# A change to a kernel

A Trainium2 kernel in Tile. Each change is traced through the code before it is run; then its result is given, and at the end why.

## The inputs

From the reference program:

~~~python
D_MODEL = 1024
BATCH = 1
SEQ = 1024
DEPTH = 1
GRID_W = 64
CTX_LEN = 256
HEAD_DIM = 64
NA_HEADS = 8
NA_WIDTH = NA_HEADS * HEAD_DIM
NA_WIN_H = 8
NA_WIN_W = 16
HY_WIDTH = D_MODEL // 2
HY_ORDER = 2
HY_SHORT = 3
HY_EMB = 33
HY_BANDS = (HY_EMB - 1) // 2
HY_FFN = 64
HY_FAST_DECAY = 0.3
HY_SLOW_DECAY = 1.5
HY_TARGET = 1e-2
HY_FILTER_SCALE = 0.008
HY_PROJ = (HY_ORDER + 1) * HY_WIDTH
FFN_HIDDEN = -(-(8 * D_MODEL) // (3 * 256)) * 256
N_MOD = 6
ROPE_THETA = 10000.0
RMS_EPS = 1e-6
NEG_INF = -1e30
IN_SPLITS = (NA_WIDTH, 2 * NA_WIDTH, 3 * NA_WIDTH, 3 * NA_WIDTH + HY_WIDTH,
             3 * NA_WIDTH + 2 * HY_WIDTH, 3 * NA_WIDTH + HY_PROJ, 3 * NA_WIDTH + HY_PROJ + D_MODEL)
IN_WIDTH = 3 * NA_WIDTH + HY_PROJ + 2 * D_MODEL
kernel_name = 'hybrid_na_hyena_dit_block'
_drawn_inputs = setup_inputs
def setup_inputs(seed: int = 0) -> dict:
    key = jax.random.key(seed)
    ks = jax.random.split(key, 32)
    f32 = jnp.float32
    def nrm(k, shape, scale):
        return jax.random.normal(k, shape, f32) * scale
    return {
        'x': nrm(ks[0], (BATCH, SEQ, D_MODEL), 1.0),
        'c': nrm(ks[1], (BATCH, D_MODEL), 1.0),
        'ctx': nrm(ks[2], (BATCH, CTX_LEN, D_MODEL), 1.0),
        'c_ctx': nrm(ks[3], (D_MODEL,), 1.0),
        'w_ada': nrm(ks[4], (DEPTH, D_MODEL, N_MOD * D_MODEL), D_MODEL ** -0.5),
        'b_ada': nrm(ks[5], (DEPTH, N_MOD * D_MODEL), 0.02),
        'norm1_g': 1.0 + nrm(ks[6], (DEPTH, D_MODEL), 0.02),
        'norm2_g': 1.0 + nrm(ks[7], (DEPTH, D_MODEL), 0.02),
        'w_in': nrm(ks[8], (DEPTH, D_MODEL, IN_WIDTH), D_MODEL ** -0.5),
        'na_rpb': nrm(ks[9], (DEPTH, NA_HEADS, 2 * NA_WIN_H - 1, 2 * NA_WIN_W - 1), 0.1),
        'hy_conv_w': nrm(ks[10], (DEPTH, HY_SHORT, HY_PROJ), HY_SHORT ** -0.5),
        'hy_conv_b': nrm(ks[11], (DEPTH, HY_PROJ), 0.02),
        'hy_ffn_w1': nrm(ks[12], (DEPTH, HY_EMB, HY_FFN), HY_EMB ** -0.5),
        'hy_ffn_b1': nrm(ks[13], (DEPTH, HY_FFN), 0.1),
        'hy_ffn_w2': nrm(ks[14], (DEPTH, HY_FFN, HY_FFN), HY_FFN ** -0.5),
        'hy_ffn_b2': nrm(ks[15], (DEPTH, HY_FFN), 0.1),
        'hy_sin_freq': 1.0 + nrm(ks[16], (DEPTH, HY_FFN), 0.05),
        'hy_ffn_w3': nrm(ks[17], (DEPTH, HY_FFN, 2 * HY_ORDER * HY_WIDTH), HY_FILTER_SCALE),
        'hy_bias': nrm(ks[18], (DEPTH, HY_ORDER, HY_WIDTH), 0.2),
        'w_na_o': nrm(ks[19], (DEPTH, NA_WIDTH, D_MODEL), NA_WIDTH ** -0.5),
        'w_hy_o': nrm(ks[20], (DEPTH, HY_WIDTH, D_MODEL), HY_WIDTH ** -0.5),
        'w_out': nrm(ks[21], (DEPTH, D_MODEL, D_MODEL), D_MODEL ** -0.5),
        'ffn_w1': nrm(ks[22], (DEPTH, D_MODEL, FFN_HIDDEN), D_MODEL ** -0.5),
        'ffn_w3': nrm(ks[23], (DEPTH, D_MODEL, FFN_HIDDEN), D_MODEL ** -0.5),
        'ffn_w2': nrm(ks[24], (DEPTH, FFN_HIDDEN, D_MODEL), FFN_HIDDEN ** -0.5),
        'final_g': 1.0 + nrm(ks[25], (D_MODEL,), 0.02),
    }
def setup_inputs(seed=0):
    import zlib
    import numpy as np
    out = dict(_drawn_inputs(seed))
    spreads = {}
    factors = {'norm1_g': 3.081, 'norm2_g': 6.051, 'na_rpb': 8.0, 'final_g': 2.835}
    for name, (base, spread) in spreads.items():
        noise = np.random.default_rng([zlib.crc32(name.encode()), seed]).standard_normal(out[name].shape)
        drawn = base * np.exp(spread * noise) if base else spread * noise
        out[name] = __import__('jax').numpy.asarray(drawn.astype(out[name].dtype))
    for name, factor in factors.items():
        out[name] = (out[name] * factor).astype(out[name].dtype)
    return out
~~~

## The kernel

This version passes the check below. Parts that the changes do not touch are left out, as marked.

~~~python
import math
from contextlib import ExitStack
import numpy as np
import concourse.bass as bass
import concourse.tile as tile
from concourse import mybir
from concourse.masks import make_identity
F32 = mybir.dt.float32
F32R = mybir.dt.float32r
AF = mybir.ActivationFunctionType
ALU = mybir.AluOpType
AX = mybir.AxisListType
PSUM = bass.MemoryType.PSUM
DRAM = bass.MemoryType.DRAM
P = 128
D = 1024
T = 1024
TC = 256
# ... lines 19 to 36 left out
def _constants():
# ... lines 38 to 43 left out
    for ci, ks in enumerate(CLASSES):
        for j, kk in enumerate(ks):
            th = TWO_PI * np.mod(n1 * (16 * k1 + kk + 0.5), 2048.0) / 2048.0
# ... lines 47 to 50 left out
            inv[ci, :, j, 0], inv[ci, :, j, 1], inv[ci, :, j, 2] = c.T, -s.T, s.T
    out["dft_f"], out["dft_i"] = fwd, inv
    L = T
# ... lines 54 to 59 left out
    out["feat"] = np.ascontiguousarray(np.concatenate([z.T, z[rev].T], 0))
    lo, hi = math.log(1e-2) / 1.5, math.log(1e-2) / 0.3
    deltas = np.abs(np.linspace(lo, hi, 512, dtype=f32))
    tr = t[rev].copy()
    tr[0] = 1000.0
    out["rates"] = np.ascontiguousarray(deltas.reshape(2, 1, 256))
    out["times"] = np.ascontiguousarray(-np.stack([t, tr], -1).reshape(8, P, 2).transpose(1, 0, 2))
    tok = np.arange(T)
    rows, cols = (tok // 64).astype(f32), (tok % 64).astype(f32)
    invf = (f32(10000.0) ** (-np.arange(16, dtype=f32) / f32(16))).astype(f32)
    cs, sn = np.zeros((P, T), f32), np.zeros((P, T), f32)
    for p in range(P):
        d = p % 64
        ang = ((rows if d < 32 else cols) * invf[d % 16]).astype(f32).astype(np.float64)
        cs[p] = np.cos(ang)
        sn[p] = np.sin(ang) * (-1.0 if d % 32 < 16 else 1.0)
    out["rope"] = np.stack([cs, sn])
    return out
def _layout(i):
    A = lambda n: np.asarray(i[n])
    C = np.ascontiguousarray
    out = {}
    out["x"] = C(A("x")[0])
# ... lines 83 to 88 stand in the diff
    out["w_in"] = C(A("w_in")[0].reshape(8, P, 40, P).transpose(2, 1, 0, 3)).reshape(40, P, D)
    rp = np.zeros((8, RPB_LEN), np.float32)
    rp[:, RPB_FRONT:RPB_FRONT + 480].reshape(8, 15, 32)[:, :, :31] = A("na_rpb")[0]
    win = np.full((8, 2, 4, P, 12, 32), NEG, np.float32)
    for rb in range(2):
        for cb in range(4):
            for q in range(P):
                r, c = q // 16, q % 16
                k0 = min(max(8 * rb + r - 4, 0), 8) - 4 * rb
                c0 = min(max(16 * cb + c - 8, 0), 48) - CBASE[cb]
                at = RPB_FRONT - 32 * r - c + 32 * (7, 3)[rb] + COFF[cb]
                grid = rp[:, at:at + 384].reshape(8, 12, 32)
                win[:, rb, cb, q, k0:k0 + 8, c0:c0 + 16] = grid[:, k0:k0 + 8, c0:c0 + 16]
    out["rpb"] = win.reshape(8, 2, 4, P, 384)
    out["cw"] = C(np.concatenate([A("hy_conv_w")[0], A("hy_conv_b")[0][None]], 0).reshape(4, 12, P).transpose(2, 1, 0))
    mlp = np.zeros((P, 2 * P + 3), np.float32)
    for j in range(2):
        r = slice(64 * j, 64 * j + 64)
        mlp[33 * j:33 * j + 33, r] = A("hy_ffn_w1")[0]
        mlp[r, P + 64 * j:P + 64 * j + 64] = A("hy_ffn_w2")[0]
        for n, k in enumerate(("hy_ffn_b1", "hy_ffn_b2", "hy_sin_freq")):
            mlp[r, 2 * P + n] = A(k)[0]
    out["mlp"] = mlp
    out["fw3"] = C(A("hy_ffn_w3")[0].reshape(64, 2, D).transpose(1, 0, 2)).reshape(P, D)
    out["hbias"] = C(A("hy_bias")[0].reshape(1, 2, 2, 256))
    for n, s in (("w_na_o", "wna"), ("w_hy_o", "why")):
        out[s] = C(A(n)[0].reshape(4, P, 8, P).transpose(2, 1, 0, 3)).reshape(8, P, 512)
    out["wout"] = C(A("w_out")[0].reshape(8, P, D))
    for n, s in (("ffn_w1", "w1"), ("ffn_w3", "w3")):
        out[s] = C(A(n)[0].reshape(8, P, NH, P).transpose(2, 1, 0, 3)).reshape(NH, P, D)
    out["w2"] = C(A("ffn_w2")[0].reshape(NH, P, D))
    out["fg"] = C(A("final_g")[None])
    return out
def _merged(*gens):
    live = [[g, n, 0] for g, n in gens]
    while live:
        live.sort(key=lambda e: (e[2] + 0.5) / e[1])
        e = live[0]
        try:
            n = next(e[0])
        except StopIteration:
            live.remove(e)
            continue
        n = 1 if n is None else n
        e[2] += n
        yield n
def _merge(*gens):
    for _ in _merged(*gens):
        pass
class Block:
    def __init__(self, tc, a, out, dump=None):
# ... lines 140 to 148 stand in the diff
    def split(self, hi, lo, src):
        self.nc.scalar.copy(hi, src)
        self.nc.vector.tensor_sub(lo, src, hi.bitcast(F32))
    def weights(self, pool, src, n=D, tag="w"):
        nc = self.nc
        raw = pool.tile([P, D], F32, tag=tag + "r", name=tag + "r")[:, :n]
        nc.sync.dma_start(raw, src)
        hi = pool.tile([P, D], F32R, tag=tag + "h", name=tag + "h")[:, :n]
# ... lines 157 to 162 stand in the diff
        n = 3 * nk
        i = 0
        for k in range(nk):
            for ww, xx in ((wl, xh), (wh, xl), (wh, xh)):
                mm = nc.tensor.matmul(ps, ww[:, k * P:(k + 1) * P], xx[:, k, pos:pos + width],
                                      start=(i == 0), stop=(i == n - 1))
                if pin:
                    self.tc.keep_in_program_order(mm)
                i += 1
    def setup(self, pool):
        nc, a = self.nc, self.a
        self.ident = pool.tile([P, P], F32, name="ident")
        make_identity(nc, self.ident)
        self.eps = pool.tile([P, 1], F32, name="eps")
# ... lines 177 to 206 stand in the diff
        nc.scalar.activation(std, ssq, AF.Sqrt, bias=self.eps, scale=1.0 / D)
        r = pool.tile([P, n], F32, tag=tag, name=tag)
        nc.vector.reciprocal(r, std)
        return r
    def turned(self, psf, xs, k):
        pt = psf.tile([P, 512], F32, tag="f", name="hT_ps")
        for j, x in enumerate(xs):
# ... lines 214 to 236 stand in the diff
            xs.append(x)
        def normed(j0, n, tag):
            for j in range(j0, j0 + n):
                junk = pool.tile([P, D], F32, tag="junk", name="junk", bufs=1)
                sq = nc.scalar.activation(junk, xs[j], AF.Square, accum_out=ssq[:, j:j + 1])
                if j0:
                    self.tc.keep_in_program_order(sq)
            r = self.rstd(pool, ssq[:, j0:j0 + n], n, tag)
            for j in range(n):
                x = xs[j0 + j]
                if j % 2 and not j0:
                    nc.scalar.activation(x, x, AF.Copy, scale=r[:, j:j + 1])
                else:
                    nc.vector.tensor_scalar_mul(x, x, r[:, j:j + 1])
        mlp = self.filter_hidden(mp, hid, psf)
# ... lines 252 to 279 stand in the diff
        self.modulated(pool, psf, xs[8:], 2, self.mod1[:, 1], hcT[0], hcT[1])
        yield
    def filter_hidden(self, pool, hid, psf):
        nc, a = self.nc, self.a
        m = pool.tile([P, 2 * P + 3], F32, name="mlp")
        nc.scalar.dma_start(m, a["mlp"])
        z = pool.tile([P, T], F32, name="feat")
        nc.scalar.dma_start(z[0:66], a["feat"])
        w1, w2, col = m[0:66, 0:P], m[:, P:2 * P], m[:, 2 * P:]
        for w, src, b, dst in ((w1, z[0:66], 0, z), (w2, z, 1, hid)):
            arg = pool.tile([P, T], F32, tag="farg", name="farg", bufs=1)
            kf = pool.tile([P, T], F32, tag="fkf", name="fkf", bufs=1)
            for h in range(2):
                sl = slice(h * 512, (h + 1) * 512)
                ps = psf.tile([P, 512], F32, tag="f", name="mlp_ps")
                self.tc.keep_in_program_order(nc.tensor.matmul(ps, w, src[:, sl], start=True, stop=True))
                nc.vector.tensor_scalar(arg[:, sl], ps, col[:, b:b + 1], col[:, 2:3], op0=ALU.add, op1=ALU.mult)
            nc.vector.tensor_scalar(kf, arg, 1.0 / TWO_PI, MAGIC, op0=ALU.mult, op1=ALU.add)
            nc.vector.tensor_scalar(kf, kf, MAGIC, None, op0=ALU.subtract)
            nc.vector.scalar_tensor_tensor(arg, kf, -C1, arg, op0=ALU.mult, op1=ALU.add)
            nc.vector.scalar_tensor_tensor(arg, kf, -C2, arg, op0=ALU.mult, op1=ALU.add)
# ... lines 301 to 303 left out
    def filters(self, pool, psf, hid, w3):
        nc, a = self.nc, self.a
        for hf in range(2):
            rates = pool.tile([P, 256], F32, tag="rates", name="rates", bufs=1)
            nc.sync.dma_start(rates, a["rates"][hf].broadcast_to((P, 256)))
            for o in range(2):
                v = [pool.tile([P, 4, 2, 256], F32, tag="v8", name="fv") for _ in range(2)]
                c0 = o * 512 + hf * 256
                for n2 in range(0, 8, 2):
                    dec, ps = [], []
                    for j in range(2):
                        dec.append(pool.tile([P, 512], F32, tag="dec", name="dec", bufs=2))
                        for n in range(2):
                            nc.scalar.activation(dec[j][:, n * 256:(n + 1) * 256], rates, AF.Exp,
                                                 scale=self.times[:, n2 + n, j:j + 1])
                        ps.append(psf.tile([P, 512], F32, tag="f", name="filt_ps"))
                    for n in range(2):
                        for j in range(2):
                            mm = nc.tensor.matmul(ps[j][:, n * 256:(n + 1) * 256],
                                                  hid[64 * j:64 * j + 64, (n2 + n) * P:(n2 + n + 1) * P],
                                                  w3[64 * j:64 * j + 64, c0:c0 + 256], start=True, stop=True)
# ... lines 325 to 334 left out
                nc.vector.scalar_tensor_tensor(v[0][0:1, 0, 0, :], b, 2.0 ** -10, v[0][0:1, 0, 0, :],
                                               op0=ALU.mult, op1=ALU.add)
# ... lines 337 to 392 left out
        ps = psf.tile([P, 512], F32, tag="f", name="dft_ps")
# ... lines 394 to 397 left out
    def conv(self, pool, psf, psc, o, hf):
# ... lines 399 to 432 left out
        def combine(ci, pb, bp):
# ... lines 434 to 443 left out
            if ci % 2:
# ... lines 445 to 451 left out
                nc.vector.scalar_tensor_tensor(w[:, 1], eb[:, 1], cb, ea[:, 1], op0=ALU.mult, op1=ALU.add)
                nc.vector.scalar_tensor_tensor(d[:, 1], eb[:, 1], -cb, ea[:, 1], op0=ALU.mult, op1=ALU.add)
                be = math.pi * (2 * kap + 1) / 8
                t = math.tan(be)
                nc.vector.scalar_tensor_tensor(w[:, 2:4, 0, :], d[:, :, 1, :], -t, d[:, :, 0, :], op0=ALU.mult, op1=ALU.add)
                nc.vector.scalar_tensor_tensor(w[:, 2:4, 1, :], d[:, :, 0, :], t, d[:, :, 1, :], op0=ALU.mult, op1=ALU.add)
# ... lines 458 to 460 left out
        for st in range(7):
            n = 0
            if 1 <= st < 5:
                us[st - 1] = list(spectra())
            if 2 <= st < 6:
                pbs[st - 2] = inverse(ys.pop(st - 2))
            if st >= 3:
                combine(st - 3, *pbs.pop(st - 3))
                n += 2 if st % 2 else 7
            if st < 4:
                parts()
                n += 1.9 if st % 2 else 5.4
            if 1 <= st < 5:
                ys[st - 1] = product(st - 1, us.pop(st - 1))
# ... lines 475 to 482 left out
        nc.vector.scalar_tensor_tensor(y[:, 2:4], w2[:, 2:4, 0, :], c2, w0[:, 2:4, 0, :], op0=ALU.mult, op1=ALU.add)
        nc.vector.tensor_sub(fl(w0[:, 0:2]), fl(w0[:, 0:2]), fl(w2[:, 0:2]))
        nc.vector.scalar_tensor_tensor(fl(w0[:, 2:4]), fl(w2[:, 2:4]), -c2, fl(w0[:, 2:4]), op0=ALU.mult, op1=ALU.add)
# ... lines 486 to 493 left out
        for c in range(2):
            st = self.stg.tile([P, T], F32, tag="o", name="yhT")
            for h in range(2):
                ps = psf.tile([P, 512], F32, tag="f", name="yh_ps")
                for n in range(4):
                    nc.tensor.transpose(ps[:, n * P:(n + 1) * P], y[:, 4 * h + n, c * P:(c + 1) * P], self.ident)
                nc.scalar.copy(st[:, h * 512:(h + 1) * 512], ps)
            nc.gpsimd.dma_start(self.yhd[2 * hf + c], st)
        yield 0.1
    def tokens(self, psc, src, n, dst):
        nc = self.nc
        for h in range((n + 3) // 4):
            m = min(4, n - 4 * h)
            ps = psc.tile([P, 512], F32, tag="c", name="tm_ps")
            for j in range(m):
                nc.tensor.transpose(ps[:, j * P:(j + 1) * P], src[:, (4 * h + j) * P:(4 * h + j + 1) * P], self.ident)
# ... lines 510 to 526 stand in the diff
            elif f < 12:
                nc.scalar.copy(st[:, sl], pt)
            elif f < 24:
                c0, c1, c2, cb = (self.cw[:, f - 12, n:n + 1] for n in range(4))
                nc.scalar.activation(st[:, sl], pt, AF.Identity, bias=cb, scale=c1)
                def tap(d0, d1, src, c):
                    nc.vector.scalar_tensor_tensor(st[:, d0:d1], src, c, st[:, d0:d1], op0=ALU.mult, op1=ALU.add)
                with self.tc.high_priority():
                    if h == 0:
                        edge = self.stg.tile([P, 1], F32, tag="edge", name="edge")
                        nc.vector.tensor_copy(edge, ps[0][:, 511:512])
                        ps.append(edge)
                        tap(1, 512, ps[0][:, 0:511], c0)
                        tap(0, 511, ps[0][:, 1:512], c2)
                    else:
                        tap(512, 513, ps[1], c0)
                        tap(513, T, ps[2][:, 0:511], c0)
                        tap(511, T - 1, ps[2], c2)
            else:
                nc.scalar.activation(st[:, sl], pt, AF.Copy if f < 32 else AF.Sigmoid)
        def finish(f, w, st):
            if 4 <= f < 12:
                pc = psc.tile([P, 512], F32, tag="c", name="ctx_ps")
                self.gemm(pc[:, 0:TC], w, hcT, 8, TC)
            for t in turn:
                self.tokens(psc, *t)
            turn.clear()
            if f < 8:
                nc.gpsimd.dma_start(self.qkd[f], st)
            elif f < 12:
                turn.append((st, 8, self.vd.rearrange("(n p) c -> p n c", p=P)[:, :, (f - 8) * P:(f - 7) * P]))
            elif f < 24:
                g, cc = (f - 12) // 4, f % 4
                turn.append((st, 8, (self.zd[0] if g == 0 else self.hxd[g - 1])[cc // 2][:, :, (cc % 2) * P:(cc % 2 + 1) * P]))
            else:
                nc.gpsimd.dma_start(self.gd[f - 24], st)
            if 4 <= f < 12:
                sc = self.stc.tile([P, TC], F32, tag="oc", name="projc")
                nc.scalar.copy(sc, pc[:, 0:TC])
                if f < 8:
# ... lines 567 to 573 stand in the diff
                    with self.tc.high_priority():
                        self.ready[f] = self.weights(wpool, self.a["w_in"][f])
            ws = [self.ready.pop(f) for f in group]
            sts = [self.stg.tile([P, T], F32, tag="o", name="proj") for _ in group]
            pss = [[] for _ in group]
            for h in range(2):
                for f, w, st, ps in zip(group, ws, sts, pss):
                    half(f, w, st, ps, h)
                    if self.fine:
                        if h:
# ... lines 584 to 591 stand in the diff
                for f, w, st in zip(group, ws, sts):
                    self.left -= 1
                    finish(f, w, st)
                    yield
    def attention(self, pool, kpool, prep, psums):
        nc, a = self.nc, self.a
        pin = self.tc.keep_in_program_order
        rope = [kpool.tile([P, T], F32, name=f"rope{j}") for j in range(2)]
        for j in range(2):
            nc.sync.dma_start(rope[j], a["rope"][j])
        vg = self.vd.rearrange("(r c) f -> r c f", c=64)
        nbias = 4
        bias = [kpool.tile([P, 640], F32, name=f"bias{i}") for i in range(nbias)]
        for b in bias:
            nc.vector.memset(b[:, 0:256], 0.0)
        swap = [i ^ 16 for i in range(32)]
        tiles = {}
        def turned(nm, src, sl, by_window):
            x = prep.tile([P, 512], F32, tag="raw", name=nm + "raw", bufs=2)
            nc.sync.dma_start(x, src[:, sl])
            s = prep.tile([P, 512], F32, tag="shuf", name="shuf", bufs=1)
            nc.vector.stream_shuffle(s, x, swap)
            yield x
            for y, t in ((x, rope[0]), (s, rope[1])):
                t = t[:, sl]
                if by_window:
                    t = t.rearrange("p (r c i) -> p c r i", c=4, i=16)
                    y = y.rearrange("p (c r i) -> p c r i", c=4, i=16)
                nc.vector.tensor_tensor(y, y, t, op=ALU.mult)
            nc.vector.tensor_add(x, x, s)
            yield x
        def values_of(pr):
            fs = slice(pr * P, (pr + 1) * P)
# ... lines 625 to 632 left out
        def keys(pr):
            tl = tiles[pr]
            tl["kr"] = [prep.tile([P, T], F32R, tag=n, name=n, bufs=2) for n in ("krh", "krl")]
            x = self.stg.tile([P, 4, P], F32, tag="tm", name="kcraw")[:, 0:2].rearrange("p a b -> p (a b)")
            nc.sync.dma_start(x, self.kcd[pr])
            tl["kc"] = [prep.tile([P, TC], F32R, tag=n, name=n, bufs=2) for n in ("kch", "kcl")]
            self.split(*tl["kc"], x)
            for h in range(2):
                sl = slice(512 * h, 512 * h + 512)
                for n, x in enumerate(turned("k", self.qkd[4 + pr], sl, False)):
                    if n:
                        self.split(tl["kr"][0][:, sl], tl["kr"][1][:, sl], x)
                    yield
        def queries(pr, h):
            for nm, x in zip(("q", "qr"), turned("q", self.qkd[pr], slice(512 * h, 512 * h + 512), True)):
                q = [prep.tile([P, 512], F32R, tag=nm + n, name=nm + n, bufs=2) for n in "hl"]
                self.split(*q, x)
                tiles[pr][nm].append(q)
# ... lines 651 to 662 left out
        def scores(it, pr, rb, cb):
# ... lines 664 to 676 left out
            order = ((1, 0), (0, 1), (0, 0))
# ... lines 678 to 724 left out
        for it in range(len(items) + 2):
# ... lines 726 to 728 left out
            pt = pst.tile([P, 1536], F32, tag="t", name="pt_ps")
# ... lines 730 to 739 left out
    def pairs_done(self, pr, rb, cb):
        if cb == 3:
            self.rows_done.append((pr, rb))
        if self.ya is not None:
            for pr, rb in self.rows_done:
                sl = slice(512 * rb, 512 * rb + 512)
                self.split(self.ya[0][:, pr, sl], self.ya[1][:, pr, sl], self.yrow[pr][:, sl])
            self.rows_done.clear()
    def hyena_out(self, pool, wpool, ps1):
# ... lines 749 to 751 left out
        for c in range(4):
            for h in range(2):
                sl = slice(h * 512, (h + 1) * 512)
                raw = self.stg.tile([P, 4, P], F32, tag="tm", name="yhraw").rearrange("p a b -> p (a b)")
# ... lines 756 to 759 left out
        for f in range(8):
            g = self.stg.tile([P, T], F32, tag="o", name="ghy")
            nc.sync.dma_start(g, self.gd[8 + f])
            for h in range(2):
                sl = slice(h * 512, (h + 1) * 512)
# ... lines 765 to 772 left out
    def ada_rows(self, pool, psf):
# ... lines 774 to 776 left out
        def sums(r, pair):
            for n, part in enumerate(pair):
                for h in range(2):
                    acc = pool.tile([P, 512], F32, tag="aacc", name="aacc", bufs=2)
                    for k in range(8):
# ... lines 782 to 784 left out
                        c = self.cs[:, 2 * k:2 * k + 1]
                        if k:
                            nc.vector.scalar_tensor_tensor(acc, w, c, acc, op0=ALU.mult, op1=ALU.add)
# ... lines 788 to 791 left out
                    for j in range(2):
                        g = 64 * h + 32 * j
                        nc.tensor.matmul(ps[g:g + 32, 0:256], ones, acc[:, 256 * j:256 * j + 256], start=True,
                                         stop=True, tile_position=(0, g))
                    rs = r[64 * h:64 * h + 64, 256 * n:256 * n + 256]
                    nc.vector.tensor_add(rs, ps[64 * h:64 * h + 64, 0:256], rs)
        for pair in ((3, 4), (2, 5)):
            r = pool.tile([P, 512], F32, tag="arow", name="arow", bufs=1)
            nc.gpsimd.memset(r, 0.0)
            for n, part in enumerate(pair):
                for j in range(4):
                    at = part * D + 256 * j
                    nc.gpsimd.dma_start(r[32 * j:32 * j + 1, 256 * n:256 * n + 256], a["b_ada"][0:1, at:at + 256])
            yield from sums(r, pair)
            for n, part in enumerate(pair):
# ... lines 807 to 809 left out
            if pair[0] == 3:
                pt = psf.tile([P, 512], F32, tag="f", name="ada_t")
                for j in range(4):
                    nc.tensor.transpose(pt[:, j * P:(j + 1) * P], r[:, j * P:(j + 1) * P], self.ident)
                v = pt.rearrange("p (n h g q) -> p n q g h", n=2, h=2, g=4)[:, :, 0]
                cols = lambda t: t.rearrange("p (g h) -> p g h", h=2)
                nc.vector.tensor_copy(cols(self.mod2[:, 1, :]), v[:, 0])
                nc.vector.scalar_tensor_tensor(cols(self.mod2[:, 0, :]), v[:, 1], 1.0, cols(self.ng[:, 1, :]),
                                               op0=ALU.add, op1=ALU.mult)
    def run(self):
        tc, nc, a = self.tc, self.nc, self.a
        with ExitStack() as top:
# ... lines 822 to 824 left out
            dt = lambda n, s: dr.tile(list(s), F32, name=n)
# ... lines 826 to 829 left out
            self.yhd = [dt(f"yh{c}", (P, T)) for c in range(4)]
            self.qkd = [dt(f"qk{c}", (P, T)) for c in range(8)]
            self.kcd = [dt(f"kc{c}", (P, TC)) for c in range(4)]
            self.vd = dt("vtok", (T, 512))
            self.vcd = dt("vctok", (TC, 512))
            self.x1d = [dt(f"x1d{j}", (P, D)) for j in range(8)]
            self.g2d = {n: [dt(f"g{n}_{c}", (P, 512)) for c in range(NH // 2)] for n in range(1, 8)}
            self.hyd = [dt(f"hyo{c}", (P, T)) for c in range(8)]
            self.modd = {j: dt(f"mod{j}", (1, D)) for j in range(2, 6)}
            self.gd = [dt(f"gate{c}", (P, T)) for c in range(16)]
            self.setup(cpool)
            rows = top.enter_context(ExitStack())
            with ExitStack() as s1:
                E0, E1 = rows.enter_context, s1.enter_context
                h1 = E0(tc.tile_pool(name="hT1", bufs=1))
                wpool = _Bufs(E0(tc.tile_pool(name="w", bufs=2)), wr=1)
# ... lines 846 to 852 stand in the diff
                psc = banks.enter_context(tc.tile_pool(name="psc", bufs=1, space=PSUM))
                psf = banks.enter_context(tc.tile_pool(name="psf", bufs=5, space=PSUM))
                first = ExitStack()
                fpool0 = first.enter_context(tc.tile_pool(name="filt0", bufs=1, side="right"))
# ... lines 857 to 871 stand in the diff
                        fgen = self.filters(_Bufs(fp, t4=1, mat=2, a=2, b=4), psf, hid, w3)
                        yield from _merged((fgen, 97), (self.ada_rows(fp, psf), 39))
                    first.close()
                    with tc.tile_pool(name="conv", bufs=4, side="right") as cp, \
                            tc.tile_pool(name="conv8", bufs=4, side="right") as c8:
                        cp = _Bufs(cp, {"v8": c8}, t4=2, bp=2)
                        for o in range(2):
                            for hf in range(2):
                                yield from self.conv(cp, psf, psc, o, hf)
                    self.fine = True
                for _ in _merged((side(), SIDE), (proj, 39)):
# ... lines 883 to 889 left out
                next(attention)
                for _ in range(AHEAD):
                    next(proj)
                banks.close()
                self.pinned = True
                while self.left:
                    next(attention)
                    next(proj)
                self.ya = [t.rearrange("p (c h) t -> p c (h t)", h=2) for t in new(h1, "ya")]
                for _ in attention:
                    next(hyena, None)
                for _ in hyena:
                    pass
                att.close()
            with ExitStack() as s3:
                E3 = s3.enter_context
                g1 = self.stg.tile([P, D], F32, tag="o", name="g1")
                nc.gpsimd.dma_start(g1, self.modd[2].broadcast_to((P, D)))
                psf = E3(tc.tile_pool(name="psf3", bufs=8, space=PSUM))
                with ExitStack() as s5:
                    xt = lambda p, js: [p.tile([P, D], F32, name=f"x1_{j}") for j in js]
                    xp = s5.enter_context(tc.tile_pool(name="x1b", bufs=1, side="right"))
                    x1b = xt(xp, range(4, 8))
                    raw = xp.tile([P, 8, 512], F32, name="h2raw")
# ... lines 914 to 916 left out
                    with tc.tile_pool(name="w4b", bufs=3, side="right") as mp:
                        with tc.tile_pool(name="w4", bufs=2, side="right") as wp:
                            last = self.mix(wp, wpool, mp, psf, g1, x1)
                        rows.close()
                        wa = _Bufs(E3(tc.tile_pool(name="wA", bufs=1)), wr=2, oh=5, ol=5, p=8, t=9)
# ... lines 922 to 945 left out
                with tc.tile_pool(name="wA2", bufs=2, side="right") as wb:
# ... lines 947 to 949 left out
    def mix(self, wp, wo, mp, psf, g1, x1):
        nc, a = self.nc, self.a
        gs = []
        load = lambda f: self.weights(wo, a["wna"][f], 512) if f < 8 else None
        after = load(0)
        for f in range(8):
            wn, after = after, load(f + 1)
            raw = wp.tile([P, D], F32, tag="wor4", name="wor", bufs=2)
# ... lines 958 to 962 left out
            for h in range(2):
                sl = slice(h * 512, (h + 1) * 512)
# ... lines 965 to 983 left out
    def rows(self, psf, x1, gs, j, name):
# ... lines 985 to 987 left out
        for h in range(2):
            sl = slice(h * 512, (h + 1) * 512)
# ... lines 990 to 1005 left out
    def sums(self, wa, psf, xs, raw, h2):
        nc = self.nc
        for k in range(4):
            b = []
            for kk in (k, k + 4):
                pt = psf.tile([P, 512], F32, tag="f", name="hT_ps")
# ... lines 1012 to 1016 left out
                nc.scalar.activation(h, pt, AF.Identity, bias=self.mod2[:, 1, kk:kk + 1],
                                     scale=self.mod2[:, 0, kk:kk + 1])
# ... lines 1019 to 1036 left out
    def product(self, ps, w, x, start=True, stop=True, pin=False):
# ... lines 1038 to 1045 left out
    def raw_weight(self, wa, src, bufs=None):
        raw = wa.tile([P, D], F32, tag="wr", name="wr", bufs=bufs)
        self.nc.sync.dma_start(raw, src)
        return raw
    def ffn_early(self, wa, psf, h2, pairs):
        nc, a = self.nc, self.a
        for i in range(pairs):
            ws, ps = [], []
            for n in ("w1", "w3"):
                with self.tc.high_priority():
                    raw = self.raw_weight(wa, a[n][i])
# ... lines 1057 to 1071 left out
    def ffn_up(self, wa, wb, psf, h2):
        nc, a = self.nc, self.a
        count = [0]
        def times(ps, src, n, start=True, stop=True):
            count[0] += 1
            self.product(ps, self.operand(wb if count[0] % 4 == 0 else wa, src), h2[n], start, stop)
        def quad(i, n, act):
            p1 = self.early.get((i, n))
            new = lambda: wa.tile([P, 512], F32, tag="t", name="t")
# ... lines 1081 to 1125 left out
        for i in (first, *range(first), *range(first + 1, NH // 2)):
            left = {}
# ... lines 1128 to 1146 left out
    def ffn_down(self, wa, pool, psf):
# ... lines 1148 to 1157 left out
        def load(q, i, pin=True):
            sl = slice(512 * (q % 2), 512 * (q % 2) + 512)
            d = nc.sync.dma_start(w2[i][:, q, :], a["w2"][i + N * (q // 2)][:, sl])
            if pin:
                self.tc.keep_in_program_order(d)
        def product(n, ps, src, start, stop, loads=lambda i: ()):
            rest = []
            for i in range(N):
                early = n == 1 and i < AHEAD
                ahead = ExitStack()
# ... lines 1168 to 1173 left out
                if early:
                    if i % 2 == 0:
                        raw = wa.tile([P, D], F32, tag="wr", name="wr")
# ... lines 1177 to 1199 left out
        banks = lambda nm: [psf.tile([P, 512], F32, tag="f", name=nm) for _ in range(4)]
        held = lambda nm: [pool.tile([P, 512], F32, name=f"{nm}_{j}") for j in range(4)]
# ... lines 1202 to 1230 left out
        for t, src in ((fg, a["fg"].broadcast_to((P, D))), (g2, self.modd[5].broadcast_to((P, D)))):
# ... lines 1232 to 1249 left out
    def close(self, wa, pool, c, src, j, h, g2, fg=None):
        nc = self.nc
        sl = slice(512 * h, 512 * h + 512)
# ... lines 1253 to 1262 left out
    def finish(self, pool, cs, ssqs, j, fg):
        nc = self.nc
        b, r = (pool.tile([P, 1], F32, tag=t, name=t, bufs=8) for t in ("rb", "r3"))
        nc.vector.tensor_scalar(b, ssqs[0], 1.0 / D, EPS, op0=ALU.mult, op1=ALU.add)
        nc.scalar.activation(r, ssqs[1], AF.Sqrt, bias=b, scale=1.0 / D)
        nc.vector.reciprocal(r, r)
        for n, (h, c) in enumerate(cs.items()):
            sl = slice(512 * h, 512 * h + 512)
            if n:
                nc.vector.scalar_tensor_tensor(c, c, r, fg[:, sl], op0=ALU.mult, op1=ALU.mult)
            else:
                nc.scalar.activation(c, c, AF.Copy, scale=r)
            nc.sync.dma_start(self.out[j * P:(j + 1) * P, sl], c)
# ... lines 1276 to 1282 left out
        self.pool, self.others, self.bufs = pool, others or {}, bufs
    def tile(self, shape, dtype, tag, name, bufs=None):
        return self.others.get(tag, self.pool).tile(shape, dtype, tag=tag, name=name, bufs=self.bufs.get(tag, bufs))
# ... lines 1286 to 1298 left out
~~~

## The check

Each version is built for the chip and then run in the instruction-level simulator with its race detector on. The run must end, and the outputs must be finite and agree with the reference within bounds. A version can fail by a data race, a semaphore race, a deadlock, NaN or inf, wrong values, a read of memory that it has not written, or a refusal by the build. The simulator fills memory that was never written with NaN and refuses most reads of bytes that still belong to an earlier tile. Tile gives a tile its slot at its first write; tiles of one tag take their slots in the order in which the code first writes them, while other ready work may be reordered; a deadlock over slots is found when the kernel is built.

## Change 1, to the kernel above

~~~diff
--- before.py
+++ after.py
@@ -83,6 +83,7 @@
     out["ctx"] = C(A("ctx")[0])
     out["cc"] = C(np.stack([A("c")[0].reshape(8, P).T, A("c_ctx").reshape(8, P).T], -1))
     out["w_ada"] = C(A("w_ada")[0].reshape(8, P, 6144))
+    out["w_ada1"] = C(A("w_ada")[0, :, :2 * D].reshape(8, P, 2, 8, P).transpose(3, 1, 0, 2, 4)).reshape(8, P, 2048)
     out["b_ada"] = C(A("b_ada")[0][None])
     out["bcol"] = C(A("b_ada")[0, :2 * D].reshape(2, 8, P).transpose(2, 0, 1))
     out["ng"] = C(np.stack([A("norm1_g")[0].reshape(8, P).T, A("norm2_g")[0].reshape(8, P).T], 1))
@@ -140,9 +141,8 @@
         self.tc, self.nc, self.a, self.out = tc, tc.nc, a, out
         self.ready = {}
         self.early = {}
-        self.turns = {}
         self.fine = self.pinned = False
-        self.left = 40
+        self.left = 36
         self.yrow = {}
         self.rows_done = []
         self.ya = None
@@ -157,6 +157,11 @@
         lo = pool.tile([P, D], F32R, tag=tag + "l", name=tag + "l")[:, :n]
         self.split(hi, lo, raw)
         return hi, lo
+    def weights_in_place(self, pools, src):
+        hi, lo = (p.tile([P, D], F32R, tag=t, name=t) for p, t in zip(pools, ("wh", "wl")))
+        raw = lo.bitcast(F32)
+        self.nc.sync.dma_start(raw, src)
+        return hi, lo, raw
     def gemm(self, ps, w, x, nk, width=512, pos=0, pin=False):
         nc = self.nc
         (wh, wl), (xh, xl) = w, x
@@ -177,30 +182,28 @@
         nc.vector.memset(self.eps, EPS)
         cc = pool.tile([P, 8, 2], F32, name="cc")
         nc.sync.dma_start(cc, a["cc"])
-        self.cs = pool.tile([P, 48], F32, name="cs")
-        nc.vector.memset(self.cs[:, 16:], 0.0)
-        nc.scalar.activation(self.cs[:, 0:16], cc.rearrange("p k w -> p (k w)"), AF.Silu)
+        self.cs = pool.tile([P, 16], F32, name="cs")
+        nc.scalar.activation(self.cs, cc.rearrange("p k w -> p (k w)"), AF.Silu)
         self.ng = pool.tile([P, 2, 8], F32, name="ng")
         self.bcol = pool.tile([P, 2, 8], F32, name="bcol")
         self.cw = pool.tile([P, 12, 4], F32, name="cw")
         self.times = pool.tile([P, 8, 2], F32, name="times")
         self.mod1 = pool.tile([P, 2, 2, 8], F32, name="mod1")
         self.mod2 = pool.tile([P, 2, 8], F32, name="mod2")
-    def ada_early(self, pool, psf, ps):
-        nc = self.nc
-        b = pool.tile([P, 512], F32, tag="htmp", name="msb", bufs=3)
-        nc.scalar.copy(b[:, 0:256], ps[:, 0:256])
-        nc.vector.tensor_copy(b[:, 256:512], ps[:, 256:512])
-        pt = psf.tile([P, 512], F32, tag="f", name="ada_t")
-        for j in range(4):
-            nc.tensor.transpose(pt[:, j * P:(j + 1) * P], b[:, j * P:(j + 1) * P], self.ident)
-        v = pt.rearrange("p (k s j w) -> p s w j k", k=4, s=2, j=2)
-        cols = lambda t: t.rearrange("p (j k) -> p j k", j=2)
-        for w in range(2):
-            sh, sc = cols(self.mod1[:, w, 1, :]), cols(self.mod1[:, w, 0, :])
-            nc.vector.tensor_tensor(sh, v[:, 0, w], cols(self.bcol[:, 0, :]), op=ALU.add)
-            nc.vector.tensor_tensor(sc, v[:, 1, w], cols(self.bcol[:, 1, :]), op=ALU.add)
-            nc.vector.scalar_tensor_tensor(sc, sc, 1.0, cols(self.ng[:, 0, :]), op0=ALU.add, op1=ALU.mult)
+    def ada_block(self, pool, psf, w, k, cs, sel):
+        nc = self.nc
+        ps = psf.tile([P, 512], F32, tag="f", name="ada_ps")
+        for n in range(8):
+            j = n % 4
+            nc.tensor.matmul(ps[32 * j:32 * j + 32, 0:256], cs[:, n], w[:, n], start=(n < 4), stop=(n >= 4),
+                             tile_position=(0, 32 * j))
+        b = pool.tile([P, 256], F32, tag="msb", name="msb", bufs=2)
+        nc.vector.tensor_copy(b, ps[:, 0:256])
+        for n in range(2):
+            nc.tensor.matmul(ps[:, 256 + 2 * n:258 + 2 * n], b[:, n * P:(n + 1) * P], sel, start=True, stop=True)
+        nc.vector.tensor_scalar(self.mod1[:, :, 1, k], ps[:, 256:258], self.bcol[:, 0, k:k + 1], None, op0=ALU.add)
+        nc.vector.tensor_scalar(self.mod1[:, :, 0, k], ps[:, 258:260], self.bcol[:, 1, k:k + 1],
+                                self.ng[:, 0, k:k + 1], op0=ALU.add, op1=ALU.mult)
     def rstd(self, pool, ssq, n, tag):
         nc = self.nc
         std = pool.tile([P, n], F32, tag=tag + "s", name=tag + "s")
@@ -214,23 +217,27 @@
             self.nc.tensor.transpose(pt[:, j * P:(j + 1) * P], x[:, k * P:(k + 1) * P], self.ident)
         return pt
     def modulated(self, pool, psf, xs, n, mod, hi, lo, raw=None):
-        nc = self.nc
-        ahead, self.turns = self.turns, {}
         for k in range(8):
-            pt = ahead[k] if k in ahead else self.turned(psf, xs, k)
-            h = raw[:, k, :] if raw is not None else pool.tile([P, 512], F32, tag="htmp", name="htmp", bufs=3)
-            if k % 2:
-                nc.vector.tensor_scalar(h[:, :n * P], pt[:, :n * P], mod[:, 0, k:k + 1], mod[:, 1, k:k + 1],
-                                        op0=ALU.mult, op1=ALU.add)
-            else:
-                nc.scalar.activation(h[:, :n * P], pt[:, :n * P], AF.Identity, bias=mod[:, 1, k:k + 1],
-                                     scale=mod[:, 0, k:k + 1])
-            self.split(hi[:, k, :], lo[:, k, :], h[:, :n * P])
-    def hidden(self, pool, wpool, mp, hid, w3, hT, hcT, psf):
+            self.chunk(pool, self.turned(psf, xs, k), n, mod, hi, lo, k, raw)
+    def chunk(self, pool, pt, n, mod, hi, lo, k, raw=None):
+        nc = self.nc
+        h = raw[:, k, :] if raw is not None else pool.tile([P, 512], F32, tag="htmp", name="htmp", bufs=3)
+        if k % 2:
+            nc.vector.tensor_scalar(h[:, :n * P], pt[:, :n * P], mod[:, 0, k:k + 1], mod[:, 1, k:k + 1],
+                                    op0=ALU.mult, op1=ALU.add)
+        else:
+            nc.scalar.activation(h[:, :n * P], pt[:, :n * P], AF.Identity, bias=mod[:, 1, k:k + 1],
+                                 scale=mod[:, 0, k:k + 1])
+        self.split(hi[:, k, :], lo[:, k, :], h[:, :n * P])
+    def hidden(self, pool, wpool, h1, mp, hid, w3, hT, hcT, psf, group):
         nc, a = self.nc, self.a
         xs = []
         ssq = pool.tile([P, 10], F32, name="ssq1")
-        ps = psf.tile([P, 512], F32, tag="f", name="ada_ps")
+        cs = pool.tile([P, 8, 32], F32, name="csp")
+        nc.vector.memset(cs, 0.0)
+        nc.vector.tensor_copy(cs[:, :, 0:2], self.cs.rearrange("p (k w) -> p k w", w=2))
+        sel = pool.tile([P, 2], F32, name="sel")
+        nc.vector.tensor_reduce(sel, self.ident.rearrange("p (j r) -> p r j", j=4)[:, 0:2, :], axis=AX.X, op=ALU.add)
         def load(j):
             x = pool.tile([P, D], F32, tag="x", name="x", bufs=8)
             nc.sync.dma_start(x, a["x"][j * P:(j + 1) * P, :] if j < 8 else a["ctx"][(j - 8) * P:(j - 7) * P, :])
@@ -252,28 +259,40 @@
         next(mlp)
         for n in ("ng", "bcol", "cw", "times"):
             nc.scalar.dma_start(getattr(self, n), a[n])
+        nc.vector.tensor_scalar(self.bcol[:, 1, :], self.bcol[:, 1, :], 1.0, None, op0=ALU.add)
+        for j in range(4):
+            load(j)
+        blocks, raws = [], {}
+        def block(k):
+            if k % 2 == 0:
+                w = h1.tile([P, 2, 8, 256], F32, tag="hTl" if k % 4 else "hTh", name="wada")
+                blocks.extend((w[:, 0], w[:, 1]))
+            nc.sync.dma_start(blocks[k].rearrange("p a b -> p (a b)"), a["w_ada1"][k])
+        for k in range(4):
+            block(k)
+            raws[k] = self.weights_in_place((wpool if k < 2 else pool,) * 2, a["w_in"][group[k]])
+        normed(0, 4, "rstd1")
+        turns = [self.turned(psf, xs[0:4], 0)]
         for k in range(8):
-            w = pool.tile([P, 2048], F32, tag="wada", name="wada", bufs=3)
-            nc.sync.dma_start(w, a["w_ada"][k, :, 0:2048])
-            for j in range(4):
-                nc.tensor.matmul(ps[32 * j:32 * j + 32, :], self.cs[:, 2 * k:2 * k + 32], w[:, j * 512:(j + 1) * 512],
-                                 start=(k == 0), stop=(k == 7), tile_position=(0, 32 * j))
-            if 1 <= k < 5:
-                load(k - 1)
-            if k == 5:
-                normed(0, 4, "rstd1")
-        self.ready[4] = self.weights(wpool, a["w_in"][4])
-        for k in range(2):
-            self.turns[k] = self.turned(psf, xs[0:4], k)
-        self.ada_early(pool, psf, ps)
-        for j in range(4, 10):
-            load(j)
-        nc.gpsimd.dma_start(w3, a["fw3"])
-        self.modulated(pool, psf, xs[0:4], 4, self.mod1[:, 0], *hT[0])
-        self.ready[5] = self.weights(wpool, a["w_in"][5])
+            self.ada_block(pool, psf, blocks[k], k, cs, sel)
+            if 1 <= k <= 4:
+                block(k + 3)
+            if k < 7:
+                turns.append(self.turned(psf, xs[0:4], k + 1))
+            self.chunk(pool, turns[k], 4, self.mod1[:, 0], *hT[0], k)
+            if k < 4:
+                self.split(*raws[k])
+                self.ready[group[k]] = raws[k][:2]
+            if k == 6:
+                for j in range(4, 10):
+                    load(j)
+                nc.gpsimd.dma_start(w3, a["fw3"])
+            if k < 7:
+                yield
         normed(4, 4, "rstd1b")
         next(mlp)
         yield
+        hT.append([h1.tile([P, 8, 512], F32R, tag=n, name="hT" + n[-1]) for n in ("hTh", "hTl")])
         self.modulated(pool, psf, xs[4:8], 4, self.mod1[:, 0], *hT[1])
         normed(8, 2, "rstd1c")
         yield
@@ -510,17 +529,20 @@
             st = self.stg.tile([P, 4, P], F32, tag="tm", name="tm")
             nc.scalar.copy(st[:, :m].rearrange("p a b -> p (a b)"), ps[:, :m * P])
             nc.gpsimd.dma_start(dst[:, 4 * h:4 * h + m], st[:, :m])
-    def project(self, groups, wpool, psg, psc, hT, hcT, between, then):
+    def project(self, groups, wpool, xpool, psg, psc, psf, hT, hcT, between, then):
         nc = self.nc
         count = [0]
         chunks = [f for g in groups for f in g]
         turn = []
         def half(f, w, st, ps, h):
-            sl = slice(h * 512, (h + 1) * 512)
             count[0] += 1
             pt = psg[0 if self.pinned else count[0] % 2].tile([P, 512], F32, tag="g", name="in_ps")
             ps.append(pt)
             self.gemm(pt, w, hT[h], 8, 512, 0, self.pinned)
+            out(f, st, ps, h)
+        def out(f, st, ps, h):
+            sl = slice(h * 512, (h + 1) * 512)
+            pt = ps[-1]
             if f < 4:
                 nc.scalar.mul(st[:, sl].rearrange("p (c r i) -> p c r i", c=4, r=8),
                               pt.rearrange("p (r c i) -> p c r i", r=8, c=4), 0.125)
@@ -567,7 +589,30 @@
                     nc.gpsimd.dma_start(self.kcd[f - 4], sc)
                 else:
                     turn.append((sc, 2, self.vcd.rearrange("(n p) c -> p n c", p=P)[:, :, (f - 8) * P:(f - 7) * P]))
-        for group in groups:
+        def opening(group, sts):
+            banks = [p.tile([P, 512], F32, tag=t, name="in_ps") for p, t in
+                     ((psg[0], "g"), (psg[1], "g"), (psc, "c"), (psf, "f"))]
+            for k in range(8):
+                next(between)
+                for n, f in enumerate(group):
+                    if n > k:
+                        continue
+                    wh, wl = self.ready[f]
+                    for kk in (range(k + 1) if n == k else (k,)):
+                        for i, (ww, xx) in enumerate(((wl, 0), (wh, 1), (wh, 0))):
+                            nc.tensor.matmul(banks[n], ww[:, kk * P:(kk + 1) * P], hT[0][xx][:, kk, :],
+                                             start=(kk == i == 0), stop=(kk == 7 and i == 2))
+            for f, st, pt in zip(group, sts, banks):
+                out(f, st, [pt], 0)
+            next(between)
+            for f, st in zip(group, sts):
+                half(f, self.ready.pop(f), st, [], 1)
+                finish(f, None, st)
+            next(between)
+        sts = [(self.stg if n < 2 else xpool).tile([P, T], F32, tag="o", name="proj") for n in range(4)]
+        opening(groups[0], sts)
+        yield
+        for group in groups[1:]:
             i = chunks.index(group[-1]) + 1
             for f in (*group, *chunks[i:i + 1]):
                 if f not in self.ready:
@@ -584,8 +629,6 @@
                             self.left -= 1
                             finish(f, w, st)
                         yield
-                if group is groups[0]:
-                    next(between)
                 if group is groups[-1] and not h:
                     then()
             if not self.fine:
@@ -846,7 +889,7 @@
                 self.stg = E0(tc.tile_pool(name="stg", bufs=2))
                 h0 = E1(tc.tile_pool(name="hT0", bufs=1))
                 new = lambda p, m: [p.tile([P, 8, 512], F32R, tag=n, name=m + n[-1]) for n in ("hTh", "hTl")]
-                hT = [new(p, "hT") for p in (h0, h1)]
+                hT = [new(h0, "hT")]
                 psg = [E1(tc.tile_pool(name="psg", bufs=1, space=PSUM))]
                 banks = ExitStack()
                 psg.append(banks.enter_context(tc.tile_pool(name="psg2", bufs=1, space=PSUM)))
@@ -857,15 +900,14 @@
                 hid = fpool0.tile([P, T], F32, name="hid")
                 w3 = fpool0.tile([P, D], F32, name="fw3")
                 hcT = [fpool0.tile([P, 8, TC], F32R, name=n) for n in ("hcTh", "hcTl")]
-                order = [[4, 5]] + [[f] for f in list(range(6, 24)) + list(range(4)) + list(range(32, 40)) + list(range(24, 30))]
+                order = [list(range(4))] + [[f] for f in list(range(4, 24)) + list(range(32, 40)) + list(range(24, 30))]
                 order.append([30, 31])
                 self.stc = first.enter_context(tc.tile_pool(name="stc", bufs=2, side="right"))
                 with tc.tile_pool(name="mlp", bufs=1, side="right") as mp:
                     with tc.tile_pool(name="x0", bufs=1, side="right") as xp:
-                        hidden = self.hidden(xp, wpool, mp, hid, w3, hT, hcT, psf)
-                        next(hidden)
+                        hidden = self.hidden(xp, wpool, h1, mp, hid, w3, hT, hcT, psf, order[0])
                         hyena = self.hyena_out(h0, wpool, psg[0])
-                        proj = self.project(order, wpool, psg, psc, hT, hcT, hidden, lambda: next(hyena))
+                        proj = self.project(order, wpool, xp, psg, psc, psf, hT, hcT, hidden, lambda: next(hyena))
                         next(proj)
                 def side():
                     with tc.tile_pool(name="filt", bufs=3, side="right") as fp:
~~~

### Trace

1. The hunks in order.
- `_layout`: new input `w_ada1`, [8, 128, 2048].
- `Block.__init__`: `turns` removed, `left` 40 → 36.
- `weights_in_place`: F32R tiles tagged `wh`, `wl`; `raw` is a bitcast of `lo`.
- `setup`: `cs` narrows to 16 columns.
- `ada_early` becomes `ada_block`: one `f` bank, tag `msb` (2 slots), writes `mod1`.
- `modulated` is split, giving `chunk`.
- `hidden`: new `csp`, `sel`; ada blocks sit in `h1` tags `hTh`/`hTl`; four weight pairs are loaded; it yields inside the k loop; `hT[1]` is made late.
- `project`: `out` is separated from `half`; `opening` holds four banks (g, g, c, f); staging tag `o` in `xpool`.
- `run`: `hT` starts with one entry, `order` begins with [0,1,2,3], and `xp` is passed as `pool` and as `xpool`.

2. Layout of `w_ada1`. The reshape gives (kin 8, p 128, s 2, kout 8, q 128), and the transpose (3,1,0,2,4) gives (kout, p, kin, s, q). Block k viewed as [P, 8, 256] therefore has n = kin and 256 = (s, q), which is what `w[:, n]` uses.

3. Is the arithmetic of `ada_block` right? n=0..3 start quadrants 0..3; n=4..7 add to the same quadrants, columns 0:256. Row 32j+w holds kin j plus kin j+4. `sel[p, r]` sums `ident[p, 32j+r]` over j, so it is 1 when p%32 == r. The second matmul gives [q, w], shift in 256:258 and scale in 258:260. `bcol[:, 1]` receives +1.0 before use, so `(ps + bcol) * ng` equals the old formula.

4. Do the later `start=True` matmuls harm columns 0:256? In the Trainium skill's account of PSUM, `first_mm` clears bits over the bank in the written quadrants and leaves the data. The four quadrant starts touch separate quadrants, and no accumulation into 0:256 follows the second pair. The numbers stand.

5. `cs` is now 16 wide. `ada_rows` reads `self.cs[:, 2 * k:2 * k + 1]`, at most column 14. `csp` is zeroed before columns 0:2 of each n are copied in, so all 32 stationary columns are written.

6. Ada slots in `h1`, one slot per tag. Block 0 opens `hTh`, block 2 `hTl`, block 4 `hTh`, block 6 `hTl`. `block(4)` is emitted at k=1 after `ada_block(0)` and `(1)`; `block(6)` at k=3 after 2 and 3; `block(7)` at k=4. Each tile is 2*8*256*4 = 16384 bytes, the same as an hT tile. `hT[1]` is allocated after block 7 is read. These turnovers need only earlier work.

7. Generator count. `opening` calls `next(between)` eight times in its loop. Calls 1..7 stop at the `yield` under `if k < 7`; call 8 runs k=7, `normed(4, 4, ...)`, `next(mlp)` and stops. Call 9 appends `hT[1]` and modulates it; call 10 does the context. `half(..., 1)` comes after call 9. `self.ready[group[k]]` is set at trip k for k<4 and first read by `n == k`. The Python lookups succeed.

8. In-place split: `raw` and `lo` share bytes. The copy to `hi` reads raw first, and the subtraction then reads and writes identical addresses with `hi` in another tile. Tile's tracking orders the DMA, the copy and the subtraction, so nothing is lost.

9. Weight slots. The line is `raws[k] = self.weights_in_place((wpool if k < 2 else pool,) * 2, ...)`. For k=0,1 the pool is `w`, with 2 slots for `wh` and `wl`: both pairs fit. For k=2,3 the pool is `xp`, opened as `tc.tile_pool(name="x0", bufs=1, side="right")`. The call is `p.tile([P, D], F32R, tag=t, name=t)` with no `bufs`, so `wh` and `wl` have one slot each there. Do pairs 2 and 3 live at the same time?

10. Pair 2's `lo` is first written by its DMA. It is read by `opening` for n=2 at k=2..7, then by `half(f, self.ready.pop(f), st, [], 1)`, a full gemm over `hT[1]`. Only then is it released. Pair 3's DMA into `lo` must wait for that release, and its `hi` likewise.

11. Does pair 2's last read need pair 3? The first write to `banks[3]`, a `psf` tile of tag `f`, occurs at k=3 with n=3: `nc.tensor.matmul(banks[n], ww[:, kk * P:...], ...)`, whose first `ww` is pair 3's `wl`. Later first writes of tag `f` include the `ada_ps` for k=4 onward and the `hT_ps` transposes of chunks 5 to 7, then all eight `hT_ps` of `modulated(..., xs[4:8], ...)` that fill `hT[1]`. Tiles of one tag are first written in code order, so these come behind `banks[3]`.

12. The ring closes:
- pair 3's `wl` DMA waits for pair 2's release;
- that release waits for `half` of f=2 on `hT[1]`;
- `hT[1]` waits for `f` tiles after `banks[3]`;
- `banks[3]` waits for pair 3.
Moving the ada block DMAs ahead on the sync queue does not help, because the ring runs through the `f` order and the two weight slots.

13. Staging tag `o` in `xpool` also has one slot for n=2 and n=3. `out` for f=3 must wait for `finish` of f=2. Meanwhile `banks[3]` keeps one of five `f` banks, leaving four for `hT[1]`, and `half` of f=2 uses a `g` bank. This alone would only serialize.

14. Space in `x0`: the 24 KiB of `wada` goes; `wh`, `wl` and `o` at 4 KiB each, `msb` 2 KiB and `csp` 1 KiB arrive. The visible sum shrinks, so a refusal for space is not indicated.

15. Weighing: the ada mathematics, layout, PSUM flags and generator counts hold. The one-slot `wh`/`wl` in `x0` must carry two pairs whose lifetimes overlap, and the cycle exists on every schedule. The forecast is a slot deadlock found when the kernel is built, before any values are computed.

Verdict before the run: it deadlocks (chance of passing: 5 in 100).

### Result

The version deadlocked.

~~~text
DeadlockException: Deadlock detected!
Tile wr_1059 (needed by I-1060, InstDMACopy from kernel.py::155) is waiting for a slot of tag 'wr' (without tag= or offset=, a tile's tag is its name) of pool 'w' (bufs=1); all of that tag's slots are held by wr_1053.
Tile wh_1055 (needed by I-1057, InstTensorCopy from kernel.py::150) is waiting for a slot of tag 'wh' (without tag= or offset=, a tile's tag is its name) of pool 'w' (bufs=2); all of that tag's slots are held by wh_337, wh_341.
Tile wl_351 (needed by I-352, InstDMACopy from kernel.py::163) is waiting for a slot of tag 'wl' (without tag= or offset=, a tile's tag is its name) of pool 'x0' (bufs=1); all of that tag's slots are held by wl_347.
Tile x_636 (needed by I-637, InstDMACopy from kernel.py::243) is waiting for a slot of tag 'x' (without tag= or offset=, a tile's tag is its name) of pool 'x0' (bufs=8); all of that tag's slots are held by x_327, x_329, x_331, x_333, x_628, x_630, x_632, x_634.
If the tiles on a line above must be live at the same time, raise bufs= for their tag or give some of them another tag.
  line 1338, in kernel: program(nc, {n: v.shape for n, v in arrays.items()})
  line 1331, in program: with tile.TileContext(nc) as tc:
~~~

## Trying a fix

Steps 9 to 12 found it: wl_351 is pair 3's `lo`, refused because pool 'x0' (bufs=1) still has wl_347, pair 2's. The wr_1059, wh_1055 and x_636 lines wait on other pools or tags and stand downstream. Only pairs 2 and 3 lack a second `wh` and `wl` slot.

~~~diff
--- before.py
+++ after.py
@@ -271,5 +271,5 @@
         for k in range(4):
             block(k)
-            raws[k] = self.weights_in_place((wpool if k < 2 else pool,) * 2, a["w_in"][group[k]])
+            raws[k] = self.weights_in_place((wpool if k < 2 else _Bufs(pool, wh=2, wl=2),) * 2, a["w_in"][group[k]])
         normed(0, 4, "rstd1")
         turns = [self.turned(psf, xs[0:4], 0)]
~~~

Pairs 2 and 3 then live together, so `banks[3]` can start and the later `f` tiles follow. In `x0`, 16 KiB of weights, 4 of `o`, 2 of `msb` and 1 of `csp` make 23 KiB plus the small `sel`, against 24 KiB of `wada` removed. The single `o` slot should only delay chunk 3, since filling `hT[1]` needs four remaining `f` banks and not that slot. Left-out pinning and later yield counts remain the risk; passing is likelier than not. Chance of passing: 72 in 100.

The patched version was refused by the build.

~~~text
DOES NOT COMPILE: [INTERNAL_ERROR] [NCC_INLA001] Unhandled exception with message: === BIR verification failed ===
Reason: Instruction output is consumed by FP32r matmult I-400 but is not rounded to FP32r
Instruction: I-339
Opcode: DMACopy
Instruction Source: (DMACopy: I-339)Source Kernel "kernel:"File "kernel.py",line 163
Output index: 0
Argument AP:
Access Pattern: [[1024,128],[1,1024]]
Offset: 0
Memory Location: {wl_338}@SB<0,58720>(128x4096)#Internal DebugInfo: <wl_338||[128, 1024]>
[cut]
~~~

### A second try, on top of the first

The slot deadlock is gone: the kernel built its schedule, and a refusal that it hid now shows. DMACopy I-339, from line 163 of `weights_in_place`, writes all 1024 columns of wl_338, and FP32r matmult I-400 reads that location; the text is cut after this. `raw = lo.bitcast(F32)` gives the DMA the bytes of the F32R tile `lo`. Step 8 rightly ordered DMA, copy and subtraction, and `split` does round `lo` later, but the verifier wants every producer of that location rounded. All four pairs share the line. The original `weights` loads a separate F32 tile. A repair can do likewise without new space: pool `w` already has one `wr` slot, and for pairs 2 and 3 `_Bufs` can send tag `wr` there, whereas a `wr` in `x0` would add 4 KiB.

~~~diff
--- before.py
+++ after.py
@@ -160,5 +160,5 @@
     def weights_in_place(self, pools, src):
         hi, lo = (p.tile([P, D], F32R, tag=t, name=t) for p, t in zip(pools, ("wh", "wl")))
-        raw = lo.bitcast(F32)
+        raw = pools[0].tile([P, D], F32, tag="wr", name="wr")
         self.nc.sync.dma_start(raw, src)
         return hi, lo, raw
@@ -271,5 +271,5 @@
         for k in range(4):
             block(k)
-            raws[k] = self.weights_in_place((wpool if k < 2 else _Bufs(pool, wh=2, wl=2),) * 2, a["w_in"][group[k]])
+            raws[k] = self.weights_in_place((wpool if k < 2 else _Bufs(pool, {"wr": wpool}, wh=2, wl=2),) * 2, a["w_in"][group[k]])
         normed(0, 4, "rstd1")
         turns = [self.turned(psf, xs[0:4], 0)]
~~~

Only `split` then writes `hi` and `lo`, both as F32R, as in `weights`. The four raw loads share one slot: load k+1 waits for split k, which needs load k and at most blocks and x tiles whose DMAs come earlier in the code, so no ring forms. Space stays as in the version that reached the verifier. Still untested are the values, the races and the later yield counts with the new order. Chance of passing: 77 in 100.

The patched version passed the check.

The run confirms both repairs for the check: the slot ring is gone, and a separate F32 raw tile satisfies the rounding rule; it was not run on a chip. The patch cures both faults. It gives up the in-place load: four raw loads share one `wr` slot, so each after the first waits for the split before it. The single `o` slot in `x0` still makes chunk 3's staging wait for chunk 2's `finish`.

## Why change 1 failed

Tiles of one tag are first written in code order, and a slot is freed only after its holder's last use. Two tiles of a one-slot tag therefore cannot be live together: the second waits for the first. The wait becomes a deadlock when the holder's last read itself stands behind the waiting tile, here through the order of the PSUM tag `f`. Before the change `self.weights(wpool, ...)` drew every pair from pool `w`, with two slots for `wh` and `wl`.

The second fault has its own rule: a DMA from a kernel input into a tile that an FP32r matmul reads must write it rounded to FP32r, and the build asks this even where the split overwrites the bytes later. Correct ordering does not satisfy it. Before the change `weights` loaded the raw values into a plain F32 tile, and only `split` wrote the F32R tiles.

On a chip. The build stops while the instructions are being ordered, so no program exists and nothing reaches a chip.

The trace in hindsight. The forecast was right, and by the true cause of the first failure. Steps 9 to 12 decided it, and the first repair, which gave `wh` and `wl` two slots, removed the deadlock. Step 8 orders the DMA, the copy and the subtraction rightly, but it did not ask whether a DMA may write a tile that an FP32r matmul reads; the build refused that next. Step 13 held that the single `o` slot would only serialize, and the patched version, which keeps that slot, passed. The passing run also supports steps 2 to 7, whose layout, PSUM flags, ada slots and generator counts stand unchanged there.

To carry over. When weights are moved into a pool with `bufs=1`, count how many tiles of each tag are live at once. Then check whether the holder's last read needs a PSUM tag whose earlier tile in code order waits for the tile still lacking a slot. When a load from a kernel input is made in place, check also that its DMA into a tile read by an FP32r matmul rounds to that type.
